# A change to a kernel

A Trainium2 kernel in raw Bass for eight cores. Each change is traced through the code before it is run; then its result is given, and at the end why.

## The inputs

From the reference program:

~~~python
D_MODEL = 1024
BATCH = 8
SEQ = 2048
DEPTH = 1
RET_HEADS = 4
RET_QK_DIM = D_MODEL // RET_HEADS
RET_V_DIM = 2 * RET_QK_DIM
RET_CHUNK = 128
DIFF_HEAD_DIM = 64
DIFF_HEADS = D_MODEL // (2 * DIFF_HEAD_DIM)
DIFF_V_DIM = 2 * DIFF_HEAD_DIM
Q_BLOCK = 128
D_FF = 2816
N_BRANCH = 2
N_SUB = 3
N_MOD = 3
EPS = 1e-6
RET_QK_W = RET_HEADS * RET_QK_DIM
RET_V_W = RET_HEADS * RET_V_DIM
DIFF_QK_W = DIFF_HEADS * 2 * DIFF_HEAD_DIM
DIFF_V_W = DIFF_HEADS * DIFF_V_DIM
GATE_W = N_BRANCH * D_MODEL
IN_W = 2 * RET_QK_W + 2 * RET_V_W + 2 * DIFF_QK_W + DIFF_V_W + GATE_W
SPLIT_POINTS = (
    RET_QK_W,
    2 * RET_QK_W,
    2 * RET_QK_W + RET_V_W,
    2 * RET_QK_W + 2 * RET_V_W,
    2 * RET_QK_W + 2 * RET_V_W + DIFF_QK_W,
    2 * RET_QK_W + 2 * RET_V_W + 2 * DIFF_QK_W,
    2 * RET_QK_W + 2 * RET_V_W + 2 * DIFF_QK_W + DIFF_V_W,
)
def setup_inputs(seed: int = 0) -> dict:
    key = jax.random.key(seed)
    ks = jax.random.split(key, 18)
    L, D, F = DEPTH, D_MODEL, D_FF
    nrm = lambda k, shape, fan_in: jax.random.normal(k, shape, jnp.float32) * fan_in ** -0.5
    return {
        "x": jax.random.normal(ks[0], (BATCH, SEQ, D), jnp.float32),
        "c": jax.random.normal(ks[1], (BATCH, D), jnp.float32),
        "w_cond": nrm(ks[2], (L, D, N_SUB * N_MOD * D), D),
        "b_cond": 0.01 * jax.random.normal(ks[3], (L, N_SUB * N_MOD * D), jnp.float32),
        "g_norm": 1.0 + 0.02 * jax.random.normal(ks[4], (L, N_SUB, D), jnp.float32),
        "w_ffn1_in": nrm(ks[5], (L, D, 2 * F), D),
        "w_ffn1_out": nrm(ks[6], (L, F, D), F),
        "w_in": nrm(ks[7], (L, D, IN_W), D),
        "w_ret_out": nrm(ks[8], (L, RET_V_W, D), RET_V_W),
        "diff_lambda": 0.1 * jax.random.normal(ks[9], (L, 4, DIFF_HEAD_DIM), jnp.float32),
        "diff_subln": 1.0 + 0.02 * jax.random.normal(ks[10], (L, DIFF_V_DIM), jnp.float32),
        "w_diff_out": nrm(ks[11], (L, DIFF_V_W, D), DIFF_V_W),
        "w_out": nrm(ks[12], (L, D, D), D),
        "w_ffn2_in": nrm(ks[13], (L, D, 2 * F), D),
        "w_ffn2_out": nrm(ks[14], (L, F, D), F),
        "g_final": 1.0 + 0.02 * jax.random.normal(ks[15], (D,), jnp.float32),
    }
~~~

## The kernel

This version passes the check below. Parts that the changes do not touch are left out, as marked.

~~~python
import contextlib
import numpy as np
import ml_dtypes
import concourse.bass as bass
import concourse.mybir as mybir
from concourse.bass_utils import run_bass_kernel_spmd
dt = mybir.dt
AF = mybir.ActivationFunctionType
ALU = mybir.AluOpType
AX = mybir.AxisListType
F32, BF16 = dt.float32, dt.bfloat16
D = 1024
S = 2048
# ... lines 14 to 16 left out
NB = S // 512
# ... lines 18 to 53 left out
def wA_free(eng, s, k):
# ... lines 55 to 59 left out
    elif k < 10:
        eng.wait_ge(s.r_pj, 48 * (k - 6) + 47)
    elif k < 14:
# ... lines 63 to 65 left out
def wB_free(eng, s, k):
# ... lines 67 to 71 left out
    elif k < 9:
        eng.wait_ge(s.r_pj, 48 * (k - 5) + 48)
    elif k < 17:
        eng.wait_ge(s.d_pj, 12 * (k - 9) + 12)
    elif k < 21:
# ... lines 77 to 79 left out
def tsl(tb, n=512):
# ... lines 81 to 152 left out
def pe_mod0(pe, t, s):
    pe.wait_ge(s.cact, 1)
    for g in range(2):
        pe.wait_ge(s.wM[g], 16)
        w = t.wM[g][:, :].rearrange("p (k c) -> p k c", k=KC)
        for fc in range(KC):
            col = g * 8 + fc
            for kc in range(KC):
                i = pe.matmul(t.ps[7][:, col:col + 1], lhsT=w[:, kc, fc * 128:(fc + 1) * 128],
                              rhs=t.c_bf[:, kc:kc + 1], start=kc == 0, stop=kc == KC - 1)
    i.then_inc(s.mod_w, 1)
def pe_mod_half(pe, t, s, n):
    g, half = divmod(n, 2)
    g += 2
    pe.wait_ge(s.wC, 16 * (n + 1))
    if n == 0:
        pe.wait_ge(s.mod, 1)
    elif n == 2:
        pe.wait_ge(s.mod, 3)
    w = t.wC[:, :].rearrange("p (k c) -> p k c", k=KC)
    for f4 in range(4):
        col = g * 8 + half * 4 + f4
        for kc in range(KC):
            i = pe.matmul(t.ps[7][:, col:col + 1], lhsT=w[:, kc, f4 * 128:(f4 + 1) * 128],
                          rhs=t.c_bf[:, kc:kc + 1], start=kc == 0, stop=kc == KC - 1)
    i.then_inc(s.wC_done, 1)
def pool_mod_half(pool, d, t, s, n):
    g, half = divmod(n, 2)
    g += 2
    if n:
        pool.wait_ge(s.wC_done, n)
    src = d.wcond[:, g * D + half * 512:g * D + (half + 1) * 512]
    pool.dma_start(out=t.wC[:, :].rearrange("p (k c) -> p k c", k=KC), in_=rows(src, KC)).then_inc(s.wC, 16)
def dve_gs(dve, t, s, i):
    c0 = i * 24
    dve.scalar_tensor_tensor(out=t.gs[:, i * 8:i * 8 + 8], in0=t.modT[:, c0 + 8:c0 + 16], scalar=1.0,
                             in1=t.gnorm[:, i * 8:i * 8 + 8], op0=ALU.add, op1=ALU.mult).then_inc(s.mod, 1)
def dve_gate(dve, t, s, i):
    c0 = i * 24
    dve.tensor_scalar(out=t.gatef[:, i * 8:i * 8 + 8], in0=t.modT[:, c0 + 16:c0 + 24],
                      scalar1=1.0 if i == 1 else 0.5, scalar2=None, op0=ALU.mult).then_inc(s.mod, 1)
def dve_mod0(dve, t, s):
    dve.wait_ge(s.mod_w, 1)
    dve.wait_ge(s.const0, 3 * 16)
    dve.tensor_tensor(out=t.modT[:, 0:16], in0=t.ps[7][:, 0:16], in1=t.bcond[:, 0:16], op=ALU.add).then_inc(s.mod, 1)
    dve.wait_ge(s.mod, 1)
    dve_gs(dve, t, s, 0)
    dve.wait_ge(s.mod, 2)
def dve_mod_gate0(dve, t, s):
    dve.wait_ge(s.wC_done, 2)
    dve.tensor_tensor(out=t.modT[:, 16:24], in0=t.ps[7][:, 16:24], in1=t.bcond[:, 16:24], op=ALU.add).then_inc(s.mod, 1)
    dve.wait_ge(s.mod, 3)
    dve_gate(dve, t, s, 0)
    dve.wait_ge(s.mod, 4)
def dve_mod12(dve, t, s):
    dve.wait_ge(s.wC_done, 14)
    dve.tensor_tensor(out=t.modT[:, 24:72], in0=t.ps[7][:, 24:72], in1=t.bcond[:, 24:72], op=ALU.add).then_inc(s.mod, 1)
    dve.wait_ge(s.mod, 5)
    for i in (1, 2):
        dve_gs(dve, t, s, i)
        dve_gate(dve, t, s, i)
    dve.wait_ge(s.mod, 9)
DC_ORDER = [0, 1, 2, 3, 5, 6, 7, 4]
def norm_chunk(i, j):
    return DC_ORDER[j] if i == 2 else j
def x_ready(eng, s, i, tb, j):
    if i == 0:
        eng.wait_ge(s.x_act if j < 4 else s.x_dve, 4 * tb + 4)
    elif i == 2:
        eng.wait_ge(s.m_res, 8 * (25 + 2 * tb) + j + 1)
    else:
        eng.wait_ge(s.f_res[0 if i == 1 else 2], NOUT - 32 + tb * 8 + j + 1)
def stat_bank(t, i, tb):
    if i == 0:
        return t.ps[6 if tb % 2 == 0 else 3]
    return t.ps[4 if i == 2 and tb < 2 else 7]
def rstd_of(t, i, tb):
    return t.rstd0[tb] if i == 0 else t.rstd[tb % 2]
# ... lines 231 to 237 stand in the diff
def pool_norm_sum(pool, t, s, i, tb):
    for j in range(1, 8):
        n = 8 * tb + j
        pool.wait_ge(s.n_sq[i], n + 1)
        if j == 1 and tb:
            pool.wait_ge(s.n_mm[i], tb)
        if j > 1:
# ... lines 245 to 267 stand in the diff
                   bias=t.eps[:, 0:1]).then_inc(s.n_sd[i], 1)
def dve_norm_rstd(dve, t, s, i, tb):
    dve.wait_ge(s.n_sd[i], tb + 1)
    r = rstd_of(t, i, tb)
    dve.reciprocal(out=r[:, :], in_=r[:, :]).then_inc(s.n_rs[i], 1)
    dve.wait_ge(s.n_rs[i], tb + 1)
def dve_norm_x(dve, t, s, i, tb, dc):
    n = tb * KC + dc
    x = t.xT[:, dc, tsl(tb)]
    if i == 3:
        dve.scalar_tensor_tensor(out=x, in0=x, scalar=t.gfin[:, dc:dc + 1], in1=rstd_of(t, i, tb)[:, :],
                                 op0=ALU.mult, op1=ALU.mult).then_inc(s.nT[i], 1)
        return
    if n >= 2:
        dve.wait_ge(s.nA[i], n - 1)
    dve.scalar_tensor_tensor(out=t.ntmp[n % 2][:, :], in0=x, scalar=t.gs[:, i * 8 + dc:i * 8 + dc + 1],
                             in1=rstd_of(t, i, tb)[:, :], op0=ALU.mult, op1=ALU.mult).then_inc(s.nT[i], 1)
def act_norm_h(act, t, s, i, tb, dc):
    n = tb * KC + dc
    act.wait_ge(s.nT[i], n + 1)
    act.activation(out=t.hT[:, dc, tsl(tb)], in_=t.ntmp[n % 2][:, :], func=AF.Identity,
                   bias=t.modT[:, i * 24 + dc:i * 24 + dc + 1]).then_inc(s.nA[i], 1)
OUT_BANK = [4 + m % 3 for m in range(128)] + [(2, 3, 6, 4, 5)[m % 5] for m in range(32)]
OUT_PREV = [max([q for q in range(m) if OUT_BANK[q] == OUT_BANK[m]], default=None) for m in range(NOUT)]
def pool_ffn_in(pool, d, t, s, i, c):
    wi = d.wf_in[0 if i == 0 else 1]
    f0, fw = FG[c]
    ka = A_FFN[i] + c
    wA_free(pool, s, ka)
    for part in range(2):
        v = t.wA[ka % 2][:, part * KC * fw:(part + 1) * KC * fw].rearrange("p (k c) -> p k c", k=KC)
        pool.dma_start(out=v, in_=rows(wi[:, part * DFF + f0:part * DFF + f0 + fw], KC)).then_inc(s.wA[ka % 2], 16)
def pool_ffn_out(pool, d, t, s, i, c):
    wo = d.wf_out[0 if i == 0 else 1]
    f0, fw = FG[c]
    kb = B_FFN[i] + c
    wB_free(pool, s, kb)
    v = t.wB[kb % 2][:, 0:NF[c] * D].rearrange("p (k c) -> p k c", k=NF[c])
    pool.dma_start(out=v, in_=rows(wo[f0:f0 + fw, :], NF[c])).then_inc(s.wB[kb % 2], 16)
def pool_ffn1(pool, d, t, s):
    pool_ffn_in(pool, d, t, s, 0, 2)
    for c in range(1, 6):
        pool_mod_half(pool, d, t, s, 3 * c - 2)
        if c < 5:
            pool_mod_half(pool, d, t, s, 3 * c - 1)
            if c + 2 < 6:
                pool_ffn_in(pool, d, t, s, 0, c + 2)
            pool_mod_half(pool, d, t, s, 3 * c)
            if c + 1 < 6:
                pool_ffn_out(pool, d, t, s, 0, c + 1)
        if c == 4:
# ... lines 319 to 326 stand in the diff
    for tb in range(3):
        pool_norm_sum(pool, t, s, 2, tb)
    pool_ffn_in(pool, d, t, s, 2, 1)
    pool_ffn_out(pool, d, t, s, 2, 1)
    pool_norm_sum(pool, t, s, 2, 3)
def pool_ffn2(pool, d, t, s):
# ... lines 333 to 340 stand in the diff
    wa, wb = (t.wA[ka % 2][:, q * KC * fw:(q + 1) * KC * fw].rearrange("p (k c) -> p k c", k=KC) for q in range(2))
    if tb == 0:
        pe.wait_ge(s.wA[ka % 2], landed(A_PARTS, ka))
    if c == 0:
        pe.wait_ge(s.nA[i], (tb + 1) * KC)
    if i == 2 and c == 0 and tb == 0:
        pe.wait_ge(s.m_res, 256)
    for ft in range(nf):
        n = PAIR0[c, tb] + ft
        pa, pb = t.ps[n % 2], t.ps[2 + n % 2]
        if n >= 2:
            pe.wait_ge(s.f_silu[i], n - 1)
        for kc in range(KC):
            a = pe.matmul(pa[:, :], lhsT=wa[:, kc, ft * 128:(ft + 1) * 128], rhs=t.hT[:, kc, tsl(tb)],
                          start=kc == 0, stop=kc == KC - 1)
        a.then_inc(s.f_pa[i], 1)
        if n >= 2:
            pe.wait_ge(s.f_act[i], n - 1)
        for kc in range(KC):
            b = pe.matmul(pb[:, :], lhsT=wb[:, kc, ft * 128:(ft + 1) * 128], rhs=t.hT[:, kc, tsl(tb)],
                          start=kc == 0, stop=kc == KC - 1)
        b.then_inc(s.f_pb[i], 1)
def pe_ffn_out(pe, t, s, i, chunks, tb, dc):
    c = chunks[0]
    m = 32 * c + tb * KC + dc
    if tb == 0 and dc == 0:
        for q in chunks:
            kb = B_FFN[i] + q
            pe.wait_ge(s.wB[kb % 2], landed(B_PARTS, kb))
    if dc == 0:
        pe.wait_ge(s.f_act[i], PAIR0[chunks[-1], tb] + NF[chunks[-1]])
    if m >= 128 and OUT_BANK[m] < 4 and m < 133:
        pe.wait_ge(s.f_act[i], NPAIR)
    elif OUT_PREV[m] is not None:
        pe.wait_ge(s.f_res[i], OUT_PREV[m] + 1)
    po = t.ps[OUT_BANK[m]]
    terms = [(q, ft) for q in chunks for ft in range(NF[q])]
    for q, ft in terms:
        wo = t.wB[(B_FFN[i] + q) % 2][:, 0:NF[q] * D].rearrange("p (k c) -> p k c", k=NF[q])
        o = pe.matmul(po[:, :], lhsT=wo[:, ft, dc * 128:(dc + 1) * 128], rhs=t.actb[q % 2][:, ft, tsl(tb)],
                      start=(q, ft) == terms[0], stop=(q, ft) == terms[-1])
    o.then_inc(s.f_po[i], 1)
# ... lines 383 to 389 stand in the diff
        if 1 <= c < 5 and tb == 3:
            for m in range(32):
                pe_ffn_out(pe, t, s, i, (c - 1,), m // 8, m % 8)
                if i == 0 and m == 15:
                    pe_mod_half(pe, t, s, 3 * c - 1)
def act_ffn_in(act, t, s, i, c, tb):
    for ft in range(NF[c]):
        n = PAIR0[c, tb] + ft
        act.wait_ge(s.f_pa[i], n + 1)
        if n >= 2:
            act.wait_ge(s.f_act[i], n - 1)
        act.activation(out=t.sa[n % 2][:, :], in_=t.ps[n % 2][:, :], func=AF.Silu).then_inc(s.f_silu[i], 1)
def dve_ffn_in(dve, t, s, i, c, tb):
    for ft in range(NF[c]):
        n = PAIR0[c, tb] + ft
        dve.wait_ge(s.f_pb[i], n + 1)
        dve.wait_ge(s.f_silu[i], n + 1)
        if c >= 2 and tb == 0 and ft == 0:
            dve.wait_ge(s.f_po[i], ffn_out_end(c - 2))
        dve.tensor_tensor(out=t.actb[c % 2][:, ft, tsl(tb)], in0=t.ps[2 + n % 2][:, :], in1=t.sa[n % 2][:, :],
                          op=ALU.mult).then_inc(s.f_act[i], 1)
def dve_ffn_res(dve, t, s, i, m):
    dc, tb = m % 8, m // 8 % 4
    if m % 32 == 0 and m:
        dve.wait_ge(s.f_res[i], m)
    dve.wait_ge(s.f_po[i], m + 1)
    dve.scalar_tensor_tensor(out=t.xT[:, dc, tsl(tb)], in0=t.ps[OUT_BANK[m]][:, :],
                             scalar=t.gatef[:, i * 8 + dc:i * 8 + dc + 1], in1=t.xT[:, dc, tsl(tb)], op0=ALU.mult,
                             op1=ALU.add).then_inc(s.f_res[i], 1)
def dve_ffn_body(dve, t, s, i):
    for c, tb in SEG[1:]:
        if i == 2 and (c, tb) in ((1, 1), (0, 2)):
            dve_norm_block(dve, t, s, 2, 2 if c else 3)
        dve_ffn_in(dve, t, s, i, c, tb)
        if i == 0 and (c, tb) == (0, 1):
            dve_norm_block(dve, t, s, 0, 2)
        if i == 0 and (c, tb) == (1, 0):
            dve_norm_block(dve, t, s, 0, 3)
        if 1 <= c < 5 and tb == 3:
            if i == 0 and c == 1:
                dve_mod_gate0(dve, t, s)
            for m in range(32 * (c - 1), 32 * c):
                dve_ffn_res(dve, t, s, i, m)
def act_ffn_body(act, t, s, i):
    for c, tb in SEG[1:]:
        if i == 2 and (c, tb) in ((1, 1), (0, 2)):
            act_norm_block(act, t, s, 2, 2 if c else 3)
            if c:
                act_norm_sd(act, t, s, 2, 3)
        act_ffn_in(act, t, s, i, c, tb)
        if i == 0 and (c, tb) == (0, 1):
            act_norm_block(act, t, s, 0, 2)
        if i == 0 and (c, tb) == (1, 0):
            act_norm_block(act, t, s, 0, 3)
        if i == 2 and (c, tb) == (0, 1):
            act_norm_squares(act, t, s, 2, 3)
            act_norm_sd(act, t, s, 2, 2)
def pe_ffn_last(pe, t, s, i):
# ... lines 448 to 455 stand in the diff
    for dc8 in range(32):
        tb, dc = divmod(dc8, KC)
        if i == 0 and tb and dc >= 4:
            act_norm_h(act, t, s, 1, tb - 1, 2 * (dc - 4))
            act_norm_h(act, t, s, 1, tb - 1, 2 * (dc - 4) + 1)
        act_norm_sq(act, t, s, i + 1, tb, dc)
        if tb and dc == 2:
            act_norm_sd(act, t, s, i + 1, tb - 1)
        if i == 2 and tb >= 2 and dc >= 4:
            act_out_tile(act, t, s, 4 * (tb - 2) + dc - 4)
def dve_ffn_last(dve, t, s, i):
    for dc8 in range(32):
        tb, dc = divmod(dc8, KC)
        dve_ffn_res(dve, t, s, i, 128 + dc8)
        if tb and dc == 2:
            dve_norm_rstd(dve, t, s, i + 1, tb - 1)
        if tb and 3 <= dc < 7:
            dve_norm_x(dve, t, s, i + 1, tb - 1, 2 * (dc - 3))
            dve_norm_x(dve, t, s, i + 1, tb - 1, 2 * (dc - 3) + 1)
        if i == 2 and tb >= 2 and dc >= 4:
            dve_out_tile(dve, t, s, 4 * (tb - 2) + dc - 4)
def act_norm_last(act, t, s, i):
    act_norm_sd(act, t, s, i, 3)
    for dc in range(KC):
        act_norm_h(act, t, s, i, 3, dc)
def dve_norm_block(dve, t, s, i, tb):
    if i or tb >= 2:
        dve_norm_rstd(dve, t, s, i, tb)
    for dc in range(KC):
        dve_norm_x(dve, t, s, i, tb, dc)
def act_norm_block(act, t, s, i, tb):
    for dc in range(KC):
        act_norm_h(act, t, s, i, tb, dc)
def act_norm_squares(act, t, s, i, tb):
    for j in range(KC):
        act_norm_sq(act, t, s, i, tb, j)
def pe_start(pe, t, s):
    pe.wait_ge(s.id32, 16)
    for tb in range(NB):
        pe_x_tiles(pe, t, s, tb)
        for j in range(KC):
            if j == 0 and tb >= 2:
                pe.wait_ge(s.n_sd[0], tb - 1)
            elif j == 0 and tb == 0:
                pe.wait_ge(s.ones, 3)
            pe.wait_ge(s.n_sq[0], 8 * tb + j + 1)
            pe.matmul(stat_bank(t, 0, tb)[:, :], lhsT=t.ones32[:, :], rhs=t.sq[j % 2][:, :], start=j == 0,
                      stop=j == KC - 1).then_inc(s.n_mm[0], 1)
    pe_mod0(pe, t, s)
    pe_ffn_in(pe, t, s, 0, 0, 0)
def act_start(act, t, s):
    for tb in range(NB):
        act_x_tiles(act, t, s, tb)
        if tb == 0:
            act.wait_ge(s.const0, 3 * 16)
            act.activation(out=t.c_bf[:, :], in_=t.c_sb[:, :], func=AF.Silu).then_inc(s.cact, 1)
            act.wait_ge(s.ones, 3)
        else:
            act_norm_sd0(act, t, s, tb - 1)
        for j in range(KC):
            n = 8 * tb + j
            x_ready(act, s, 0, tb, j)
            if n >= 2:
                act.wait_ge(s.n_mm[0], n - 1)
            act.activation(out=t.sq[j % 2][:, :], in_=t.xT[:, j, tsl(tb)], func=AF.Square).then_inc(s.n_sq[0], 1)
    act_norm_sd0(act, t, s, 3)
    act.wait_ge(s.mod, 1)
    act_norm_block(act, t, s, 0, 0)
    act_norm_block(act, t, s, 0, 1)
    act_ffn_in(act, t, s, 0, 0, 0)
def act_norm_sd0(act, t, s, tb):
    act.wait_ge(s.n_mm[0], 8 * (tb + 1))
    act.activation(out=rstd_of(t, 0, tb)[:, :], in_=stat_bank(t, 0, tb)[:, :], func=AF.Sqrt, scale=1.0 / D,
                   bias=t.eps[:, 0:1]).then_inc(s.n_sd[0], 1)
def dve_start(dve, t, s):
    dve.memset(t.ones32[:, :], 1.0).then_inc(s.ones, 1)
    dve.memset(t.nhalf[:, :], -0.5).then_inc(s.ones, 1)
    dve.memset(t.eps[:, :], EPS).then_inc(s.ones, 1)
    for tb in range(NB):
        dve_x_tiles(dve, t, s, tb)
        if tb >= 2:
            dve_norm_rstd(dve, t, s, 0, tb - 2)
    dve_mod0(dve, t, s)
    dve_norm_block(dve, t, s, 0, 0)
    dve_norm_block(dve, t, s, 0, 1)
    dve_ffn_in(dve, t, s, 0, 0, 0)
RQ = [q for q in range(64) if q % 16 != 15]
R_UPD = [sum(1 for x in RQ if x < q) for q in range(65)]
# ... lines 544 to 550 left out
R_EVAC = _evac_counts()
def r_wait_proj(eng, s, p):
    e, n = R_EVAC[p]
    eng.wait_ge(s.r_ea if e == "act" else s.r_ed, n)
def pool_ret_in(pool, d, t, s, h):
    ka = A_RET + h
    wA_free(pool, s, ka)
    off = 0
    for o, n in ((O_RQ + h * 256, 256), (O_RK + h * 256, 256), (O_RV + h * 512, 512)):
        v = t.wA[ka % 2][:, off:off + KC * n].rearrange("p (k c) -> p k c", k=KC)
        pool.dma_start(out=v, in_=rows(d.win[:, o:o + n], KC)).then_inc(s.wA[ka % 2], 16)
        off += KC * n
def pool_ret_gate(pool, d, t, s, h):
    src = rows(d.win[:, O_RG + h * 512:O_RG + (h + 1) * 512], KC)
    if h == 0:
        pool.wait_ge(s.wC_done, 14)
        pool.dma_start(out=t.wC[:, :].rearrange("p (k c) -> p k c", k=KC), in_=src).then_inc(s.wC, 16)
        return
    kb = B_RET + h - 1
    wB_free(pool, s, kb)
    pool.dma_start(out=t.wB[kb % 2][:, :].rearrange("p (k c) -> p k c", k=KC), in_=src).then_inc(s.wB[kb % 2], 16)
def pool_ret(pool, d, t, s):
    for q in range(64):
        h = q // 16
        if q % 16 == 0:
            if h == 0:
                pool.wait_ge(s.f_po[0], NOUT)
            else:
                pool.wait_ge(s.r_R, 4 * 15 * h)
            pool.memset(t.r_R32[:, :, :], 0.0).then_inc(s.r_zero, 1)
            if h < 3:
                pool_ret_gate(pool, d, t, s, h + 1)
            if 1 <= h < 3:
                pool_ret_in(pool, d, t, s, h + 1)
        pool.wait_ge(s.r_var, q + 1)
        if q >= 2:
            pool.wait_ge(s.r_nbf, q - 1)
        pool.tensor_tensor(out=t.r_mv[q % 2][:, 3:4], in0=t.r_mv[q % 2][:, 2:3], in1=t.nhalf[:, 0:1],
                           op=ALU.pow).then_inc(s.r_pow, 1)
def pe_ret_proj(pe, t, s, q, parts=(0, 1, 2)):
    b, c = divmod(q, 4)
    h, tb = divmod(b, 4)
    ka, kb = A_RET + h, B_RET + h - 1
    wA, wB = t.wA[ka % 2], t.wC if h == 0 else t.wB[kb % 2]
    wq = wA[:, 0:2048].rearrange("p (k c) -> p k c", k=KC)
    wk = wA[:, 2048:4096].rearrange("p (k c) -> p k c", k=KC)
    wv = wA[:, 4096:8192].rearrange("p (k c) -> p k c", k=KC)
    wg = wB[:, :].rearrange("p (k c) -> p k c", k=KC)
    tok = slice(tb * 512 + c * 128, tb * 512 + (c + 1) * 128)
    for part in parts:
        p = 3 * q + part
        if h == 0 and c == 0 and part == 0:
            pe.wait_ge(s.nA[1], 8 * (tb + 1))
        if q % 16 == 0 and part == 0:
            pe.wait_ge(s.wA[ka % 2], landed(A_PARTS, ka))
        if q % 16 == 0 and part == 2:
            if h == 0:
                pe.wait_ge(s.wC, 16 * 15)
            else:
                pe.wait_ge(s.wB[kb % 2], landed(B_PARTS, kb))
        if p >= 2:
            r_wait_proj(pe, s, p - 2)
        w, cc = (wq, c) if c < 2 else (wk, c - 2)
        for kc in range(KC):
            if part == 0:
                i = pe.matmul(t.ps[p % 2][:, :], lhsT=w[:, kc, cc * 128:(cc + 1) * 128], rhs=t.hT[:, kc, tsl(tb)],
                              start=kc == 0, stop=kc == KC - 1)
            else:
                i = pe.matmul(t.ps[p % 2][:, :], lhsT=t.hT[:, kc, tok], rhs=(wv if part == 1 else wg)[:, kc, :],
                              start=kc == 0, stop=kc == KC - 1)
        i.then_inc(s.r_pj, 1)
def pe_ret_tg(pe, t, s, q):
    pe.wait_ge(s.r_gtd, q + 1)
    if q >= 1:
        pe.wait_ge(s.r_gst, q)
    for e4 in range(4):
        i = pe.transpose(out=t.psT7[:, e4 * 128:(e4 + 1) * 128], in_=t.r_gtd[q % 2][:, e4 * 128:(e4 + 1) * 128],
                         identity=t.idb[:, :])
    i.then_inc(s.r_tg, 1)
# ... lines 630 to 636 stand in the diff
    for q in range(64):
        b, c = divmod(q, 4)
        bi, cs, n = b % 2, slice(c * 128, (c + 1) * 128), q % 16
        qT, kT, v = t.r_qT[bi], t.r_kT[bi], t.r_v[bi]
        if c == 0:
            r_wait_proj(pe, s, 3 * (q + 1))
            r_wait_proj(pe, s, 3 * (q + 3))
        if q >= 1:
            pe.wait_ge(s.r_PT, q)
        for dq in range(2):
            i = pe.matmul(t.ps[2][:, 0:128], lhsT=kT[:, dq, cs], rhs=qT[:, dq, cs], start=dq == 0, stop=dq == 1)
        i.then_inc(s.r_qk, 1)
        if n != 15:
            if R_UPD[q] >= 1:
                pe.wait_ge(s.r_k2, R_UPD[q])
            for dq in range(2):
                i = pe.transpose(out=t.psT6[:, dq * 128:(dq + 1) * 128], in_=kT[:, dq, cs], identity=t.idb[:, :])
            i.then_inc(s.r_kt, 1)
        if q + 4 < 64:
            pe_ret_proj(pe, t, s, q + 4)
        pe.wait_ge(s.r_PT, q + 1)
        if q >= 1:
            pe.wait_ge(s.r_osb, q)
        r_wait_proj(pe, s, 3 * q + 1)
        i = pe.matmul(t.ps[3][:, :], lhsT=t.r_PT[q % 2][:, :], rhs=v[:, c, :], start=True, stop=n == 0)
        if n > 0:
            pe.wait_ge(s.r_R, 4 * R_UPD[q])
            for dq in range(2):
                i = pe.matmul(t.ps[3][:, :], lhsT=qT[:, dq, cs], rhs=t.r_Rbf[:, dq, :], start=False, stop=dq == 1)
        i.then_inc(s.r_o, 1)
        if n != 15:
            pe.wait_ge(s.r_k2, R_UPD[q] + 1)
            if n == 0 and q:
                pe.wait_ge(s.r_R, 4 * R_UPD[q])
            for dq in range(2):
                i = pe.matmul(t.ps[4 + dq][:, :], lhsT=t.r_k2[R_UPD[q] % 2][:, dq * 128:(dq + 1) * 128], rhs=v[:, c, :],
                              start=True, stop=True)
            i.then_inc(s.r_kv, 1)
        if q >= 3:
            pe_ret_tg(pe, t, s, q - 3)
    pe_ret_tg(pe, t, s, 61)
    pe_ret_tg(pe, t, s, 62)
    pe_ret_tg(pe, t, s, 63)
def act_ret_proj(act, t, s, q):
    b, c = divmod(q, 4)
    bi, p = b % 2, 3 * q
    if c < 2:
        act.wait_ge(s.r_pj, p + 1)
        act.activation(out=t.r_qT[bi][:, c, :], in_=t.ps[p % 2][:, :], func=AF.Copy).then_inc(s.r_ea, 1)
    act.wait_ge(s.r_pj, p + 2)
    act.activation(out=t.r_v[bi][:, c, :], in_=t.ps[(p + 1) % 2][:, :], func=AF.Copy).then_inc(s.r_ea, 1)
    act.wait_ge(s.r_pj, p + 3)
    if q >= 8:
        act.wait_ge(s.r_gtd, q - 7)
    act.activation(out=t.r_sg[bi][:, c, :], in_=t.ps[p % 2][:, :], func=AF.Silu).then_inc(s.r_ea, 1)
def act_ret_e2(act, t, s, q):
    j, m = q % 2, t.r_mv[q % 2]
    act.wait_ge(s.r_nm, q + 1)
    if q >= 2:
        act.wait_ge(s.r_gtd, q - 1)
    act.activation(out=t.r_nbf[j][:, :], in_=t.r_osb[j][:, :], func=AF.Identity, scale=m[:, 3:4],
                   bias=m[:, 4:5]).then_inc(s.r_nbf, 1)
def act_ret_tg(act, t, s, q):
    b, c = divmod(q, 4)
    act.wait_ge(s.r_tg, q + 1)
    if c == 0 and b >= 2:
        act.wait_ge(s.rsp[b % 2], 32 * (b // 2))
    act.activation(out=t.r_gst[b % 2][:, :, c * 128:(c + 1) * 128],
                   in_=t.psT7[:, 0:512].rearrange("p (a b) -> p a b", a=4), func=AF.Copy).then_inc(s.r_gst, 1)
def act_ret(act, t, s):
    for q in range(4):
        act_ret_proj(act, t, s, q)
    for q in range(64):
        n = q % 16
        if n != 15:
            u = R_UPD[q]
            act.wait_ge(s.r_kt, u + 1)
            if u >= 2:
                act.wait_ge(s.r_kv, u - 1)
# ... lines 716 to 735 left out
def dve_ret_kT(dve, t, s, q):
    b, c = divmod(q, 4)
# ... lines 738 to 743 left out
def dve_ret_e2(dve, t, s, q):
    b, c = divmod(q, 4)
# ... lines 746 to 797 left out
def sp_ret(sp, d, t, s):
    for b in range(16):
        h, tb = divmod(b, 4)
# ... lines 801 to 804 left out
UNITS = [(qb, kt) for qb in range(NB) for kt in range(4 * qb + 4)]
NU = len(UNITS)
LAG = 2
QB_LAST = [UNITS.index((qb, 4 * qb + 3)) for qb in range(NB)]
PROJ_AT = (2, 6, 9, 12, 14, 17, 20, 23, 26, 29, 32, 35)
ACC = 130
def bank7_uses():
    out = [("g", 0, i) for i in (3, 7, 11)]
    for g in range(7 * NU):
        h, u = divmod(g, NU)
# ... lines 815 to 817 left out
def epi_at(g):
    h, u = divmod(g - LAG, NU)
# ... lines 820 to 827 left out
def pool_diff(pool, d, t, s):
# ... lines 829 to 840 left out
    for h in range(8):
# ... lines 842 to 845 left out
        for qb in range(NB):
# ... lines 847 to 857 left out
def sp_diff(sp, d, t, s):
# ... lines 859 to 861 left out
    for h in range(8):
        for qb in range(NB):
# ... lines 864 to 903 left out
def pe_diff_scores(pe, t, s, g):
    h, u = divmod(g, NU)
# ... lines 906 to 918 left out
def pe_diff_pv(pe, t, s, g):
    h, u = divmod(g, NU)
# ... lines 921 to 932 left out
def pe_diff(pe, t, s):
# ... lines 934 to 941 left out
    for g in range(8 * NU + LAG + 1):
        h, u = divmod(g, NU)
# ... lines 944 to 963 left out
def dve_diff_evac(dve, t, s, h, i):
# ... lines 965 to 970 left out
    elif i % 2:
# ... lines 972 to 977 left out
def dve_diff_epi1(dve, t, s, e):
    h, qb = divmod(e, 4)
# ... lines 980 to 1006 left out
def dve_diff(dve, t, s):
# ... lines 1008 to 1014 left out
    for g in range(8 * NU + LAG + 1):
        h, u = divmod(g, NU)
# ... lines 1017 to 1022 left out
def m_after_products(pe, s, k, bank):
    yc, what = divmod(bank, 4)
    if what < 2:
        pe.wait_ge(s.m_s, 2 * (2 * k + yc) + what + 1)
    else:
        pe.wait_ge(s.m_t if what == 2 else s.m_u, 2 * k + yc + 1)
def m_after_out(pe, s, k, bank):
    pe.wait_ge(s.m_res, 8 * k + DC_ORDER.index(bank) + 1)
def m_bank_free(pe, s, k, bank):
    if k % 8 == 1:
        m_after_products(pe, s, k - 1, bank)
    elif k:
        m_after_out(pe, s, k - 1 if k % 8 == 0 else k - 2, bank)
def pool_merge_load(pool, d, t, s, qd):
    ka, kb, c0 = A_MRG + qd, B_MRG + qd, qd * 256
    wA_free(pool, s, ka)
    if qd == 1:
        pool.wait_ge(s.d_pv, 8 * NU)
    off = 0
    for src, k in ((d.wro[:, c0:c0 + 256], 16), (d.wdo[:, c0:c0 + 256], 8),
                   (d.win[:, O_G0 + c0:O_G0 + c0 + 256], 8)):
        v = t.wA[ka % 2][:, off:off + k * 256].rearrange("p (k c) -> p k c", k=k)
        pool.dma_start(out=v, in_=rows(src, k)).then_inc(s.wA[ka % 2], 16)
        off += k * 256
    wB_free(pool, s, kb)
    v = t.wB[kb % 2][:, 0:2048].rearrange("p (k c) -> p k c", k=8)
    pool.dma_start(out=v, in_=rows(d.win[:, O_G1 + c0:O_G1 + c0 + 256], 8)).then_inc(s.wB[kb % 2], 16)
    v = t.wB[kb % 2][:, 2048:4096].rearrange("p (k c) -> p k c", k=2)
    pool.dma_start(out=v, in_=rows(d.wout[c0:c0 + 256, :], 2)).then_inc(s.wB[kb % 2], 16)
def pool_merge(pool, d, t, s):
    for qd in range(1, 4):
        pool_merge_load(pool, d, t, s, qd)
def sp_merge(sp, d, t, s):
    sp.wait_ge(s.rsp[0], 32 * 8)
    sp.wait_ge(s.rsp[1], 32 * 8)
    sp.wait_ge(s.dsp[0], 16 * 4)
    sp.wait_ge(s.dsp[1], 16 * 4)
    sp.wait_ge(s.d_nrm, 8 * NB)
    for k in range(32):
        if k >= 2:
            sp.wait_ge(s.m_pd, 2 * (k - 1))
        sp.dma_start(out=t.m_gin[k % 2][:, :, :], in_=d.ret_sp[k % 8]).then_inc(s.m_gi[k % 2], 16)
        sp.dma_start(out=t.m_din[k % 2][:, :, :], in_=d.diff_sp[k % 8]).then_inc(s.m_di[k % 2], 16)
def m_weights(t, qd):
    wA, wB = t.wA[(A_MRG + qd) % 2], t.wB[(B_MRG + qd) % 2]
    return (wA[:, 0:4096].rearrange("p (k c) -> p k c", k=16), wA[:, 4096:6144].rearrange("p (k c) -> p k c", k=8),
            wA[:, 6144:8192].rearrange("p (k c) -> p k c", k=8), wB[:, 0:2048].rearrange("p (k c) -> p k c", k=8),
            wB[:, 2048:4096].rearrange("p (k c) -> p k c", k=2))
def pe_merge_out(pe, t, s, k, behind_products):
    wou = m_weights(t, k // 8)[4]
    pe.wait_ge(s.m_y, 2 * k + 2)
    for dc in DC_ORDER:
        if behind_products and dc == 4 and k in (27, 29):
            pe.wait_ge(s.n_sd[2], (k - 27) // 2 + 1)
        elif behind_products:
            m_after_products(pe, s, k + 1, dc)
        else:
            m_after_out(pe, s, k - 1, dc)
        for yc in range(2):
            i = pe.matmul(t.ps[dc][:, 0:TB], lhsT=wou[:, yc, dc * 128:(dc + 1) * 128], rhs=t.m_yT[k % 2][:, yc, :],
                          start=yc == 0, stop=yc == 1)
        i.then_inc(s.m_po, 1)
def pe_merge(pe, t, s):
    pe.wait_ge(s.d_oall, 8 * NB)
    for k in range(32):
        qd, tb = divmod(k, 8)
        wro, wdo, wg0, wg1, wou = m_weights(t, qd)
        if tb == 0:
            if k:
                pe_merge_out(pe, t, s, k - 1, False)
            pe.wait_ge(s.wA[(A_MRG + qd) % 2], landed(A_PARTS, A_MRG + qd))
            pe.wait_ge(s.wB[(B_MRG + qd) % 2], landed(B_PARTS, B_MRG + qd))
        for yc in range(2):
            ys = slice(yc * 128, (yc + 1) * 128)
            for g, w in enumerate((wg0, wg1)):
                m_bank_free(pe, s, k, 4 * yc + g)
                for kc in range(8):
                    i = pe.matmul(t.ps[4 * yc + g][:, 0:TB], lhsT=w[:, kc, ys], rhs=t.hT[:, kc, tsl(tb, TB)],
                                  start=kc == 0, stop=kc == 7)
                i.then_inc(s.m_pg, 1)
            m_bank_free(pe, s, k, 4 * yc + 2)
            if yc == 0:
                pe.wait_ge(s.m_gi[k % 2], 16 * (k // 2 + 1))
                pe.wait_ge(s.m_di[k % 2], 16 * (k // 2 + 1))
            for kc in range(16):
                i = pe.matmul(t.ps[4 * yc + 2][:, 0:TB], lhsT=wro[:, kc, ys], rhs=t.m_gin[k % 2][:, kc, :],
                              start=kc == 0, stop=kc == 15)
            i.then_inc(s.m_pr, 1)
            m_bank_free(pe, s, k, 4 * yc + 3)
            for kc in range(8):
                i = pe.matmul(t.ps[4 * yc + 3][:, 0:TB], lhsT=wdo[:, kc, ys], rhs=t.m_din[k % 2][:, kc, :],
# ... lines 1114 to 1120 stand in the diff
def act_merge(act, t, s):
    act.wait_ge(s.d_nrm, 8 * NB)
    act.wait_ge(s.dsp[0], 16 * 4)
    act.wait_ge(s.dsp[1], 16 * 4)
    for k in range(32):
        for yc in range(2):
            n = 2 * k + yc
            for g in range(2):
                act.wait_ge(s.m_pg, 2 * n + g + 1)
                if n >= 2 and g == 0:
                    act.wait_ge(s.m_u, n - 1)
                dst = (t.m_s0, t.m_s1)[g][n % 2]
                act.activation(out=dst[:, :], in_=t.ps[4 * yc + g][:, 0:TB], func=AF.Sigmoid).then_inc(s.m_s, 1)
        if k in (28, 30):
            act_norm_sd(act, t, s, 2, (k - 28) // 2)
        if k == 30:
            act_norm_block(act, t, s, 2, 0)
        if k in (26, 28, 30):
            act_norm_squares(act, t, s, 2, (k - 26) // 2)
def dve_merge_out(dve, t, s, k):
    tb = k % 8
    if k >= 8:
        dve.wait_ge(s.m_res, 8 * (k - 8) + 8)
    for j, dc in enumerate(DC_ORDER):
        dve.wait_ge(s.m_po, 8 * k + j + 1)
        dve.scalar_tensor_tensor(out=t.xT[:, dc, tsl(tb, TB)], in0=t.ps[dc][:, 0:TB],
                                 scalar=t.gatef[:, 8 + dc:8 + dc + 1], in1=t.xT[:, dc, tsl(tb, TB)], op0=ALU.mult,
                                 op1=ALU.add).then_inc(s.m_res, 1)
def dve_merge(dve, t, s):
    for k in range(32):
        tb = k % 8
        if tb == 0 and k:
            dve_merge_out(dve, t, s, k - 1)
        for yc in range(2):
            n = 2 * k + yc
            dve.wait_ge(s.m_pr, n + 1)
            dve.wait_ge(s.m_s, 2 * n + 1)
            if n >= 2:
                dve.wait_ge(s.m_y, n - 1)
            dve.tensor_tensor(out=t.m_t[n % 2][:, :], in0=t.ps[4 * yc + 2][:, 0:TB], in1=t.m_s0[n % 2][:, :],
                              op=ALU.mult).then_inc(s.m_t, 1)
            dve.wait_ge(s.m_pd, n + 1)
            dve.wait_ge(s.m_s, 2 * n + 2)
            dve.tensor_tensor(out=t.m_uq[n % 2][:, :], in0=t.ps[4 * yc + 3][:, 0:TB], in1=t.m_s1[n % 2][:, :],
                              op=ALU.mult).then_inc(s.m_u, 1)
            dve.wait_ge(s.m_u, n + 1)
            dve.wait_ge(s.m_t, n + 1)
            if k >= 2 and yc == 0:
                dve.wait_ge(s.m_po, 8 * (k - 1))
            dve.tensor_tensor(out=t.m_yT[k % 2][:, yc, :], in0=t.m_t[n % 2][:, :], in1=t.m_uq[n % 2][:, :],
                              op=ALU.add).then_inc(s.m_y, 1)
        if tb > 0:
            dve_merge_out(dve, t, s, k - 1)
        if k == 29:
            dve_norm_block(dve, t, s, 2, 0)
    dve_merge_out(dve, t, s, 31)
def pe_ffn2_first(pe, t, s):
    pe_ffn_in(pe, t, s, 2, 0, 0)
def act_ffn2_first(act, t, s):
    act_norm_block(act, t, s, 2, 1)
    act_ffn_in(act, t, s, 2, 0, 0)
def dve_ffn2_first(dve, t, s):
    dve_norm_block(dve, t, s, 2, 1)
    dve_ffn_in(dve, t, s, 2, 0, 0)
def out_banks(t, k):
    return (t.ps[0], t.ps[1]) if k < 8 else tuple(t.ps[2 * ((k - 8) % 3) + half] for half in range(2))
def out_slot(k):
    return k % 2 if k < 8 else 2 + k % 4
def out_free(eng, s, k):
    if 2 <= k < 8:
        eng.wait_ge(s.o_dma[k % 2], 16 * (k // 2))
    elif k >= 12:
        eng.wait_ge(s.o_dma[2 + k % 4], 16)
def pe_out_tile(pe, t, s, k):
    tb, c = divmod(k, 4)
    pe.wait_ge(s.nT[3], 8 * (tb + 1))
    if k >= 8:
        pe.wait_ge(s.f_res[2], NOUT)
    back = 1 if k < 9 else 3
    for half in range(2):
        if k >= 1 and not 9 <= k < 11:
            pe.wait_ge(s.o_act if half == 0 else s.o_dve, k - back + 1)
        for j in range(4):
            i = pe.transpose(out=out_banks(t, k)[half][:, j * 128:(j + 1) * 128],
                             in_=t.xT[:, half * 4 + j, k * 128:(k + 1) * 128], identity=t.id32[:, :])
        i.then_inc(s.o_tr, 1)
def act_out_tile(act, t, s, k):
    act.wait_ge(s.o_tr, 2 * k + 1)
    out_free(act, s, k)
    act.activation(out=t.ost[out_slot(k)][:, 0:512], in_=out_banks(t, k)[0][:, :], func=AF.Copy).then_inc(s.o_act, 1)
def dve_out_tile(dve, t, s, k):
    dve.wait_ge(s.o_tr, 2 * k + 2)
# ... lines 1213 to 1219 stand in the diff
    act_norm_sd(act, t, s, 3, 3)
    for k in range(8, NT):
        act_out_tile(act, t, s, k)
def dve_end(dve, t, s):
    dve_norm_rstd(dve, t, s, 3, 3)
    for dc in range(KC):
        dve_norm_x(dve, t, s, 3, 3, dc)
        if dc in (1, 4):
            dve_out_tile(dve, t, s, 8 + dc // 4)
    for k in range(10, NT):
        dve_out_tile(dve, t, s, k)
def sp_final(sp, d, t, s):
    for k in range(NT):
        sp.wait_ge(s.o_act, k + 1)
        sp.wait_ge(s.o_dve, k + 1)
        sp.dma_start(out=d.out[k * 128:(k + 1) * 128, :], in_=t.ost[out_slot(k)][:, :]).then_inc(s.o_dma[out_slot(k)], 16)
    for slot in range(6):
        sp.wait_ge(s.o_dma[slot], 16 * (4 if slot < 2 else 2))
def pe_program(pe, d, t, s):
    pe_start(pe, t, s)
    pe_ffn_body(pe, t, s, 0)
    pe_ffn_last(pe, t, s, 0)
    pe_ret(pe, t, s)
    pe_diff(pe, t, s)
    pe_merge(pe, t, s)
    pe_ffn2_first(pe, t, s)
    pe_ffn_body(pe, t, s, 2)
    pe_ffn_last(pe, t, s, 2)
    pe_end(pe, t, s)
def act_program(act, d, t, s):
    act_start(act, t, s)
    act_ffn_body(act, t, s, 0)
    act_lambda(act, t, s)
    act.wait_ge(s.mod, 5)
    act_ffn_last(act, t, s, 0)
    act_norm_last(act, t, s, 1)
    act_ret(act, t, s)
    act_diff(act, t, s)
    act_merge(act, t, s)
    act_ffn2_first(act, t, s)
    act_ffn_body(act, t, s, 2)
    act_ffn_last(act, t, s, 2)
    act_end(act, t, s)
def dve_program(dve, d, t, s):
    dve_start(dve, t, s)
    dve_ffn_body(dve, t, s, 0)
    dve_lambda(dve, t, s)
    dve_mod12(dve, t, s)
    dve_ffn_last(dve, t, s, 0)
    dve_neglam(dve, t, s)
    dve_norm_block(dve, t, s, 1, 3)
    dve_ret(dve, t, s)
    dve_diff(dve, t, s)
    dve_merge(dve, t, s)
    dve_ffn2_first(dve, t, s)
    dve_ffn_body(dve, t, s, 2)
    dve_ffn_last(dve, t, s, 2)
    dve_end(dve, t, s)
def pool_program(pool, d, t, s):
    pool_setup(pool, d, t, s)
    pool_ffn1(pool, d, t, s)
    pool_ret(pool, d, t, s)
    pool_diff(pool, d, t, s)
    pool_merge(pool, d, t, s)
    pool_ffn2_first(pool, d, t, s)
    pool_ffn2(pool, d, t, s)
def sp_program(sp, d, t, s):
    sp_setup(sp, d, t, s)
    sp_ret(sp, d, t, s)
    sp_diff(sp, d, t, s)
    sp_merge(sp, d, t, s)
    sp_final(sp, d, t, s)
def dram(nc):
    d = Bag()
    def din(name, shape, dtype=F32):
        return nc.dram_tensor(name, list(shape), dtype, kind="ExternalInput").ap()
    d.x = din("x", [S, D])
    d.c = din("c", [128, KC])
    d.wcond = din("w_cond", [D, 9 * D])
# ... lines 1299 to 1320 left out
def memory(nc):
# ... lines 1322 to 1332 left out
    t.ones32 = al("ones32", [128, 128], F32)
# ... lines 1334 to 1361 left out
    t.sq = [f(f"sq{k}", [128, 512], F32) for k in range(2)]
    t.nacc = f("nacc", [128, 512], F32)
# ... lines 1364 to 1412 left out
def semaphores(nc, es):
# ... lines 1414 to 1424 left out
    s.n_sq, s.n_add, s.n_mm, s.n_sd, s.n_rs = ([one(f"{n}{i}") for i in range(4)] for n in ("n_sq", "n_add", "n_mm", "n_sd", "n_rs"))
# ... lines 1426 to 1434 left out
    s.m_pg, s.m_pr, s.m_pd, s.m_s, s.m_t, s.m_u, s.m_y, s.m_po, s.m_res = (one(n) for n in ("m_pg", "m_pr", "m_pd", "m_s", "m_t", "m_u", "m_y", "m_po", "m_res"))
# ... lines 1436 to 1522 left out
~~~

## The check

Each version is built for the chip and then run in the instruction-level simulator with its race detector on. The run must end, and the outputs must be finite and agree with the reference within bounds. A version can fail by a data race, a semaphore race, a deadlock, NaN or inf, wrong values, a read of memory that it has not written, or a refusal by the build. The simulator fills memory that was never written with NaN and refuses most reads of bytes that still belong to an earlier tile. The race detector takes semaphore waits and drains, with what follows from them, as order. Queue order serves between TensorE's matmuls and transposes, except in the row-tile case below; on another engine it does not order a compute instruction's write after an earlier compute instruction's read, whatever the distance. It also counts as data races, when nothing orders them, two engines on one PSUM bank and 32-partition quadrant, reads included; two matmuls from different row tiles of one tiling mode into one bank and quadrant; and two Pool instructions in which different Q7 cores both read or both write the same 16 partitions, the cores being counted from each operand's start partition. A wait on an engine's compute instruction covers its earlier compute instructions. Most reads of SBUF or PSUM bytes last written under another tensor's name are refused, padding included.

## Change 1, to the kernel above

~~~diff
--- before.py
+++ after.py
@@ -231,7 +231,9 @@
 def act_norm_sq(act, t, s, i, tb, j):
     n = 8 * tb + j
     x_ready(act, s, i, tb, j)
-    if n >= 2:
+    if n >= 2 and i != 2:
+        act.wait_ge(s.n_mm[i], n - 1)
+    elif n >= 2:
         b, q = divmod(n - 2, 8)
         act.wait_ge(s.n_add[i], 7 * b + max(q, 1))
     act.activation(out=t.sq[n % 2][:, :], in_=t.xT[:, norm_chunk(i, j), tsl(tb)], func=AF.Square).then_inc(s.n_sq[i], 1)
@@ -245,23 +247,27 @@
             pool.wait_ge(s.n_add[i], 7 * tb + j - 1)
         pool.tensor_tensor(out=t.nacc[:, :], in0=t.sq[0][:, :] if j == 1 else t.nacc[:, :], in1=t.sq[n % 2][:, :],
                            op=ALU.add).then_inc(s.n_add[i], 1)
-def pe_norm_mm(pe, t, s, i, tb):
-    if i == 2:
-        if tb < 2:
-            m_after_products(pe, s, 28 + 2 * tb, 4)
-        elif tb == 2:
-            pe.wait_ge(s.m_res, 256)
-        else:
-            pe.wait_ge(s.n_sd[2], 3)
-    elif tb:
+def pe_norm_mm(pe, t, s, tb):
+    if tb < 2:
+        m_after_products(pe, s, 28 + 2 * tb, 4)
+    elif tb == 2:
+        pe.wait_ge(s.m_res, 256)
+    else:
+        pe.wait_ge(s.n_sd[2], 3)
+    pe.wait_ge(s.n_add[2], 7 * (tb + 1))
+    pe.matmul(stat_bank(t, 2, tb)[:, :], lhsT=t.ones32[:, :], rhs=t.nacc[:, :], start=True,
+              stop=True).then_inc(s.n_mm[2], 1)
+def pe_norm_part(pe, t, s, i, n):
+    tb, j = divmod(n, 8)
+    if j == 0 and tb:
         pe.wait_ge(s.n_sd[i], tb)
-    elif i == 1:
+    elif n == 0 and i == 1:
         pe.wait_ge(s.mod, 5)
-    pe.wait_ge(s.n_add[i], 7 * (tb + 1))
-    pe.matmul(stat_bank(t, i, tb)[:, :], lhsT=t.ones32[:, :], rhs=t.nacc[:, :], start=True,
-              stop=True).then_inc(s.n_mm[i], 1)
+    pe.wait_ge(s.n_sq[i], n + 1)
+    pe.matmul(stat_bank(t, i, tb)[:, :], lhsT=t.ones32[:, :], rhs=t.sq[n % 2][:, :], start=j == 0,
+              stop=j == 7).then_inc(s.n_mm[i], 1)
 def act_norm_sd(act, t, s, i, tb):
-    act.wait_ge(s.n_mm[i], tb + 1)
+    act.wait_ge(s.n_mm[i], tb + 1 if i == 2 else 8 * (tb + 1))
     if tb >= 2:
         act.wait_ge(s.nT[i], 8 * (tb - 1))
     act.activation(out=rstd_of(t, i, tb)[:, :], in_=stat_bank(t, i, tb)[:, :], func=AF.Sqrt, scale=1.0 / D,
@@ -319,8 +325,6 @@
             pool_ret_in(pool, d, t, s, 0)
     pool_ret_gate(pool, d, t, s, 0)
     pool_ret_in(pool, d, t, s, 1)
-    for tb in range(NB):
-        pool_norm_sum(pool, t, s, 1, tb)
 def pool_ffn2_first(pool, d, t, s):
     pool_ffn_in(pool, d, t, s, 2, 0)
     pool_ffn_out(pool, d, t, s, 2, 0)
@@ -333,8 +337,6 @@
     for c in range(2, 6):
         pool_ffn_in(pool, d, t, s, 2, c)
         pool_ffn_out(pool, d, t, s, 2, c)
-    for tb in range(NB):
-        pool_norm_sum(pool, t, s, 3, tb)
 def pe_ffn_in(pe, t, s, i, c, tb):
     nf, fw = NF[c], FG[c][1]
     ka = A_FFN[i] + c
@@ -383,7 +385,7 @@
 def pe_ffn_body(pe, t, s, i):
     for c, tb in SEG[1:]:
         if i == 2 and (c, tb) in ((1, 0), (1, 1)):
-            pe_norm_mm(pe, t, s, 2, 2 + tb)
+            pe_norm_mm(pe, t, s, 2 + tb)
         pe_ffn_in(pe, t, s, i, c, tb)
         if i == 0 and c and tb % 2 == 0:
             pe_mod_half(pe, t, s, 3 * (c - 1) + tb // 2)
@@ -448,8 +450,8 @@
     for dc8 in range(32):
         tb, dc = divmod(dc8, KC)
         pe_ffn_out(pe, t, s, i, (4, 5), tb, dc)
-        if tb and dc == 2:
-            pe_norm_mm(pe, t, s, i + 1, tb - 1)
+        if dc8 >= 2:
+            pe_norm_part(pe, t, s, i + 1, dc8 - 2)
         if i == 2 and tb >= 2 and 3 <= dc < 7:
             pe_out_tile(pe, t, s, 4 * (tb - 2) + dc - 3)
 def act_ffn_last(act, t, s, i):
@@ -630,7 +632,8 @@
 def pe_ret(pe, t, s):
     pe.wait_ge(s.const_b, 32)
     pe_ret_proj(pe, t, s, 0, (0, 1))
-    pe_norm_mm(pe, t, s, 1, 3)
+    pe_norm_part(pe, t, s, 1, 30)
+    pe_norm_part(pe, t, s, 1, 31)
     pe_ret_proj(pe, t, s, 0, (2,))
     for q in range(1, 4):
         pe_ret_proj(pe, t, s, q)
@@ -1114,7 +1117,7 @@
                               start=kc == 0, stop=kc == 7)
             i.then_inc(s.m_pd, 1)
         if k in (28, 30):
-            pe_norm_mm(pe, t, s, 2, (k - 28) // 2)
+            pe_norm_mm(pe, t, s, (k - 28) // 2)
         if tb > 0:
             pe_merge_out(pe, t, s, k - 1, True)
     pe_merge_out(pe, t, s, 31, False)
@@ -1213,7 +1216,8 @@
     out_free(dve, s, k)
     dve.tensor_copy(out=t.ost[out_slot(k)][:, 512:1024], in_=out_banks(t, k)[1][:, :]).then_inc(s.o_dve, 1)
 def pe_end(pe, t, s):
-    pe_norm_mm(pe, t, s, 3, 3)
+    pe_norm_part(pe, t, s, 3, 30)
+    pe_norm_part(pe, t, s, 3, 31)
     for k in range(8, NT):
         pe_out_tile(pe, t, s, k)
 def act_end(act, t, s):
~~~

### Trace

1. The diff, hunk by hunk.
 - `act_norm_sq`: for i != 2 the wait before overwriting `t.sq[n % 2]` becomes `n_mm[i] >= n - 1`; i == 2 keeps the `n_add` wait.
 - `pe_norm_mm` is narrowed to i = 2. The new `pe_norm_part` issues one fp32 matmul per 512-column square, into `stat_bank`, with one `n_mm[i]` increment each. `act_norm_sd` waits for `8 * (tb + 1)` when i != 2.
 - `pool_ffn1` and `pool_ffn2` lose the `pool_norm_sum` loops for i = 1 and 3.
 - `pe_ffn_body` and `pe_merge` drop an argument.
 - `pe_ffn_last` calls `pe_norm_part(i + 1, dc8 - 2)` from dc8 = 2 on.
 - `pe_ret` and `pe_end` issue parts 30 and 31.

2. Operand legality of the new matmul. `lhsT=t.ones32` is [128,128] fp32, `rhs=t.sq[n % 2]` is [128,512] fp32, and the output is 512 fp32 columns, one 2 KiB bank. `pe_start` issues the same shapes for norm 0. The bytes of `sq` are written by the `Square` activation under the same name, and `n_sq[i] >= n + 1` precedes the read. This closes.

3. Accumulation in the bank. `start=j == 0` and `stop=j == 7` give groups of eight on `ps[7]` for i = 1 and 3. Between the parts PE issues `pe_ffn_out` matmuls, whose `OUT_BANK[m]` for m >= 128 is one of 2, 3, 6, 4, 5. For i = 2, `pe_out_tile(k < 8)` writes banks 0 and 1. The Trainium skill's page "PSUM — Partial Sum Buffer" states that a first matmul clears the written-bits of its own bank only, so the interleaving does not disturb bank 7. Bank 7 last held modulation columns, and for n = 0, i = 1 `mod >= 5` covers DVE's read of them.

4. Coverage of the parts. In `pe_ffn_last`, dc8 = 2 issues part 0, dc8 = 17 issues part 15, and dc8 = 31 issues part 29. Parts 30 and 31 follow in `pe_ret` for i = 1 and `pe_end` for i = 3. That is 32 matmuls, matching `8 * (tb + 1)` = 32 at tb = 3. The counts agree.

5. Reuse of `sq`. Square n writes slot n % 2, last read by part n - 2, which is matmul number n - 1. The wait `n_mm[i] >= n - 1` is exactly that. For n = 0 and 1 of i = 1 there is no wait here, but the norm-0 matmuls were covered by ACT's own earlier `act.wait_ge(s.n_mm[0], 8 * (tb + 1))` at tb = 3, value 32. The overwrite is ordered.

6. Does Pool's removed work carry a wait something else needs? The loops waited on `n_sq`, `n_add` and `n_mm` and incremented `n_add[1]` and `n_add[3]`. The remaining `n_add` waits are for i = 2: the branch in `act_norm_sq`, and `pe_norm_mm` with `n_add[2]`. `pool_ret` starts with `f_po[0] >= NOUT` before its memset. No remaining wait names `n_add[1]` or `n_add[3]`.

7. First trips at i = 0, so norm index 1. PE dc8 = 0 and 1 issue output matmuls 128 and 129. At dc8 = 2 PE issues m = 130, then part 0, which needs `n_sq[1] >= 1`. Square 0 needs `f_res[0] >= NOUT - 32 + 1`, and DVE gives that after `f_po[0] >= 129`. PE has passed that point, so part 0 runs. ACT at dc8 = 2 needs `n_mm[1] >= 1`, given by part 0. The pattern repeats through part 7 at PE dc8 = 9, leaving `n_mm[1]` = 8. No cycle appears in block 0.

8. The block boundary, PE side. At dc8 = 10, tb = 1, dc = 2, PE calls `pe_norm_part(..., 1, 8)`, so `tb, j = divmod(8, 8)` = 1, 0. The branch `if j == 0 and tb` gives `pe.wait_ge(s.n_sd[1], 1)`. PE therefore cannot issue part 8 until the tb = 0 Sqrt has finished on ACT.

9. The block boundary, ACT side. Does ACT reach that Sqrt without needing part 8? In `act_ffn_last`, dc8 = 8 runs square 8, which waits `n_mm[1] >= 7`; this is met. dc8 = 9 runs square 9, which waits `n_mm[1] >= 8`; part 7 meets it. At dc8 = 10 the body runs `act_norm_sq(act, t, s, i + 1, tb, dc)` first, and only after it `if tb and dc == 2: act_norm_sd(act, t, s, i + 1, tb - 1)`. Square 10 has n = 10, i = 1, so it waits `n_mm[1] >= 9`. The ninth increment of `n_mm[1]` is part 8.

10. Following the two waits. PE stands at part 8 waiting for `n_sd[1] >= 1`. ACT stands at square 10 waiting for `n_mm[1] >= 9`, ahead of the only instruction that would raise `n_sd[1]` to 1. Could another line supply either count? `n_mm[1]` is raised only by `pe_norm_part` with i = 1. `n_sd[1]` is raised only by `act_norm_sd`, called for i = 1 from `act_ffn_last` after square 10 and later from `act_norm_last`. Neither can come earlier, since each engine's program reaches them only past the blocked wait. The cycle is closed.

11. Why the old order did not block here: square 10 waited for `n_add[1] >= 8`, which Pool supplied after `n_mm[1] >= 1`, and the tb = 0 matmul carried no `n_sd` wait. PE, not waiting for `n_sd`, reached it at dc8 = 10. The change moved the slot release of square 10 behind a matmul that itself waits for the Sqrt.

12. Remaining places. The i = 2 path keeps its one matmul per block, and `tb + 1` still matches. Its `nacc` reads keep their waits. Norm 3 would meet the same cycle at dc8 = 10 of the second `pe_ffn_last`, but the first is met earlier.

13. Weighing. No race was found in the parts before block 1: `sq` is guarded both ways and bank 7 is exclusive to the statistic. The wait cycle between PE part 8 and ACT square 10 in the first FFN's tail rests on fixed program order and exact counts, so it occurs on every schedule. The forecast is that the run stops there with PE and ACT blocked and the other engines starving behind them.

Verdict before the run: it deadlocks (chance of passing: 2 in 100).

### Result

The version deadlocked.

~~~text
DeadlockException: Deadlock detected!
simulate(): machine quiescent with 5 timeline(s) still parked — deadlock:
  Core 0: PE waits for ACT, ACT waits for PE.
  Core 0: PE is stuck at I-3303 (EventSemaphore, just before kernel.py:267): n_sd1 (Sem150) is 0 and must be >= 1. ACT I-19003 (Activation, kernel.py:273) would add 1, but comes 3 instructions after I-19000, where ACT is stuck; 3 more instructions would add to it.
  Core 0: ACT is stuck at I-19000 (EventSemaphore, just before kernel.py:239): n_mm1 (Sem146) is 8 and must be >= 9. PE I-3305 (Matmult, kernel.py:267) would add 1, but comes 2 instructions after I-3303, where PE is stuck; 23 more instructions would add to it.
  Core 0: SP is stuck at I-27924 (EventSemaphore, just before kernel.py:806): r_gst (Sem196) is 0 and must be >= 4. ACT I-19202 (Activation, kernel.py:707) would add 1, but comes 202 instructions after I-19000, where ACT is stuck; 63 more instructions would add to it.
  Core 0: PL is stuck at I-27422 (EventSemaphore, just before kernel.py:582): f_po0 (Sem169) is 139 and must be >= 160. PE I-3314 (Matmult, kernel.py:382) would add 1, but comes 11 instructions after I-3303, where PE is stuck; 20 more instructions would add to it.
  Core 0: DVE is stuck at I-22820 (EventSemaphore, just before kernel.py:278): n_sd1 (Sem150) is 0 and must be >= 1. ACT I-19003 (Activation, kernel.py:273) would add 1, but comes 3 instructions after I-19000, where ACT is stuck; 3 more instructions would add to it.
~~~

## Trying a fix

Steps 8 to 10 found this cycle: PE, before line 267, needs n_sd1 >= 1 while ACT, before line 239, needs n_mm1 >= 9 and has 8. The eight statistic matmuls of block 0 suffice for the Sqrt, so `act_ffn_last` must issue it before square 10, for norms 1 and 3 alike.

~~~diff
--- before.py
+++ after.py
@@ -461,7 +461,7 @@
             act_norm_h(act, t, s, 1, tb - 1, 2 * (dc - 4))
             act_norm_h(act, t, s, 1, tb - 1, 2 * (dc - 4) + 1)
-        act_norm_sq(act, t, s, i + 1, tb, dc)
         if tb and dc == 2:
             act_norm_sd(act, t, s, i + 1, tb - 1)
+        act_norm_sq(act, t, s, i + 1, tb, dc)
         if i == 2 and tb >= 2 and dc >= 4:
             act_out_tile(act, t, s, 4 * (tb - 2) + dc - 4)
~~~

At dc8 = 10 the Sqrt finds `n_mm` at 8, releases part 8, and part 8 supplies the ninth count for square 10. Blocks 1 and 2 repeat this; `nT >= 8` for the third Sqrt comes from DVE at dc8 = 14. The bank still waits for its reader. The remaining risk is Pool's memset of `r_R32`, which no longer follows the norm-1 sums and could share bytes with `sq` in the left-out allocation. That risk looks moderate to small. Chance of passing: 84 in 100.

The patched version passed the check.

The run confirms the cure for norms 1 and 3: no cycle or race is left in the simulator. The patched version was not run on a chip. It adds no wait and keeps the whole change; it gives up starting square 10 ahead of the Sqrt on ACT. A third `sq` slot would also release square 10 without part 8. The forecast's worry about bytes of `r_R32` was a guess at left-out lines.

## Why change 1 failed

The rule is in the code: each engine runs its program in order, so a wait blocks everything behind it, the instruction that would end the other engine's wait included. Before the change, a Pool add released the slot, behind a matmul with no wait for the Sqrt, so the late Sqrt was harmless. A chip would be expected to hang too: the Trainium skill's page "Debugging Trainium Hangs" names an unsatisfiable set of semaphore waits as a cause.

The trace in hindsight. Steps 8 to 10 decided it, and they hold. Step 6's list of the remaining `n_add` waits is short: it leaves out Pool's own `pool.wait_ge(s.n_add[i], 7 * tb + j - 1)` in `pool_norm_sum`, which the printed code now calls only for i = 2. Step 11's old count holds: `divmod(8, 8)` gives b = 1, q = 0, so the wait was 7 + 1 = 8. The message's `f_po0` of 139 fits m = 138 issued before part 8. Step 12's second cycle, for norm 3, was not reached in the failing run; the patched version lacks it, since both norms use the same edited lines. The pass also supports the `sq` reuse closed in step 5 and bank 7 in step 3, in the simulator only.

To carry over. When a buffer's release is moved from one engine's counter to matmuls that themselves wait on a later result, run both engines' programs by hand across the block boundary, and check that the result is issued ahead of the first wait that needs the next block's matmul.
